# A change to a kernel

A Trainium2 kernel in Tile. Each change is traced through the code before it is run; then its result is given, and at the end why.

## The inputs

From the reference program:

~~~python
D_MODEL = 1024
BATCH = 1
SEQ = 512
DEPTH = 1
PLE_DIM = 256
GLA_HEADS = 4
GLA_DK = D_MODEL // 8
GLA_DV = D_MODEL // 4
GLA_GATE_RANK = 16
GLA_GATE_TAU = 16.0
GLA_CHUNK = 64
MOBA_HEADS = 8
MOBA_DH = D_MODEL // 8
MOBA_BLOCK = 256
MOBA_TOPK = 3
MOBA_QCHUNK = 32
D_FF = 4 * D_MODEL
EPS = 1e-6
IN_SPLITS = (
    GLA_HEADS * GLA_DK,
    GLA_HEADS * GLA_DK,
    GLA_HEADS * GLA_DV,
    GLA_GATE_RANK,
    GLA_HEADS * GLA_DV,
    MOBA_HEADS * MOBA_DH,
    MOBA_HEADS * MOBA_DH,
    MOBA_HEADS * MOBA_DH,
    D_MODEL,
    D_MODEL,
)
N_IN = sum(IN_SPLITS)
kernel_name = 'hybrid_gla_moba_gated_block'
_drawn_inputs = setup_inputs
def setup_inputs(seed: int = 0) -> dict:
    key = jax.random.key(seed)
    ks = jax.random.split(key, 20)
    def nrm(k, shape, fan_in, scale=1.0):
        return jax.random.normal(k, shape, jnp.float32) * (scale * fan_in ** -0.5)
    def gain(k, shape):
        return 1.0 + 0.05 * jax.random.normal(k, shape, jnp.float32)
    return {
        'x': jax.random.normal(ks[0], (BATCH, SEQ, D_MODEL), jnp.float32),
        'p': jax.random.normal(ks[1], (DEPTH, BATCH, SEQ, PLE_DIM), jnp.float32),
        'norm_mix': gain(ks[2], (DEPTH, D_MODEL)),
        'w_in': nrm(ks[3], (DEPTH, D_MODEL, N_IN), D_MODEL),
        'gla_gate_w2': nrm(ks[4], (DEPTH, GLA_GATE_RANK, GLA_HEADS * GLA_DK), GLA_GATE_RANK),
        'gla_gate_b': 0.1 * jax.random.normal(ks[5], (DEPTH, GLA_HEADS * GLA_DK), jnp.float32),
        'gla_out_norm': gain(ks[6], (DEPTH, GLA_HEADS, GLA_DV)),
        'moba_q_norm': gain(ks[7], (DEPTH, MOBA_DH)),
        'moba_k_norm': gain(ks[8], (DEPTH, MOBA_DH)),
        'w_branch_a': nrm(ks[9], (DEPTH, GLA_HEADS * GLA_DV, D_MODEL), GLA_HEADS * GLA_DV),
        'w_branch_b': nrm(ks[10], (DEPTH, MOBA_HEADS * MOBA_DH, D_MODEL), MOBA_HEADS * MOBA_DH),
        'w_out': nrm(ks[11], (DEPTH, D_MODEL, D_MODEL), D_MODEL, 0.5),
        'norm_mlp': gain(ks[12], (DEPTH, D_MODEL)),
        'w_up': nrm(ks[13], (DEPTH, D_MODEL, D_FF), D_MODEL),
        'w_down': nrm(ks[14], (DEPTH, D_FF, D_MODEL), D_FF, 0.5),
        'norm_ple': gain(ks[15], (DEPTH, D_MODEL)),
        'w_ple_gate': nrm(ks[16], (DEPTH, D_MODEL, D_MODEL), D_MODEL),
        'w_ple': nrm(ks[17], (DEPTH, PLE_DIM, D_MODEL), PLE_DIM, 0.5),
    }
def setup_inputs(seed=0):
    import zlib
    import numpy as np
    out = dict(_drawn_inputs(seed))
    spreads = {}
    factors = {'norm_mix': 3.034,
     'gla_gate_w2': 3.316,
     'gla_gate_b': 7.771,
     'gla_out_norm': 6.732,
     'moba_q_norm': 8.0,
     'moba_k_norm': 8.0,
     'norm_ple': 200.0,
     'norm_mlp': 7.497,
     'p': 5.672,
     'w_ple_gate': 8.0,
     'w_ple': 5.676}
    for name, (base, spread) in spreads.items():
        noise = np.random.default_rng([zlib.crc32(name.encode()), seed]).standard_normal(out[name].shape)
        drawn = base * np.exp(spread * noise) if base else spread * noise
        out[name] = __import__('jax').numpy.asarray(drawn.astype(out[name].dtype))
    for name, factor in factors.items():
        out[name] = (out[name] * factor).astype(out[name].dtype)
    return out
~~~

## The kernel

This version passes the check below.

~~~python
from contextlib import ExitStack
import concourse.bass as bass
import concourse.tile as tile
from concourse import mybir
from concourse._compat import with_exitstack
from concourse.masks import make_identity
F32 = mybir.dt.float32
F32R = mybir.dt.float32r
AF = mybir.ActivationFunctionType
ALU = mybir.AluOpType
PSUM = bass.MemoryType.PSUM
P = 128
T = 512
D = 1024
KT = D // P
NT = T // P
EPS = 1e-6
MH = 8
GH = 4
QSCALE = float(P) ** -0.5
C_MIX, C_MLP, C_PLE, C_ON, C_Q, C_K, C_B, NCOL = 0, 8, 16, 24, 32, 33, 34, 38
N_MQK, N_GQK, N_GR, N_GA, N_GB = 0, 16, 24, 32, 40
@with_exitstack
def kernel_body(ctx: ExitStack, tc: tile.TileContext, xT, pT, w_in, w_val, w_glr, w2, cols,
                      w_a, w_b, w_out, w_up, w_down, w_gate, w_ple, outT):
    nc = tc.nc
    const = ctx.enter_context(tc.tile_pool(name="const", bufs=1))
    big = ctx.enter_context(tc.tile_pool(name="big", bufs=1))
    wp = ctx.enter_context(tc.tile_pool(name="wp", bufs=3))
    tmp = ctx.enter_context(tc.tile_pool(name="tmp", bufs=2))
    accp = ctx.enter_context(tc.tile_pool(name="acc", bufs=2, space=PSUM))
    auxp = ctx.enter_context(tc.tile_pool(name="aux", bufs=6, space=PSUM))
    ctx.enter_context(tc.manual_schedule())
    uid = [0]
    def nm(s):
        uid[0] += 1
        return f"{s}_{uid[0]}"
    def f32(ap):
        return ap.bitcast(F32)
    def slot(tag, shape, dt=F32):
        return big.tile(shape, dt, tag=tag, name=nm(tag))
    ATT0 = 5
    NWARM = 8
    BUFS = {"e": 3, "s": 1}
    WHI, WLO = 5, 4
    def tt(tag, dt=F32):
        return tmp.tile([P, T], dt, tag=tag, name=nm(tag), bufs=BUFS.get(tag, 2))
    def bank(pool=auxp, tag="aux"):
        return pool.tile([P, T], F32, tag=tag, name=nm(tag))
    def c3(a):
        return a.rearrange("p (n c) -> p n c", c=P)
    V, A, G, PE = nc.vector, nc.scalar, nc.gpsimd, nc.tensor
    A.preload_act_table_set("natural_log_exp_and_others")
    col = const.tile([P, NCOL], F32, name="col")
    A.dma_start(out=col, in_=cols)
    def split(hi, lo, src, eng=None):
        A.activation(hi, src, AF.Copy)
        (eng or V).tensor_tensor(lo, src, f32(hi), ALU.subtract)
    def scaled_split(hi, lo, x, g):
        A.activation(hi, x, AF.Copy, scale=g)
        V.scalar_tensor_tensor(lo, x, g, f32(hi), ALU.mult, ALU.subtract)
    def mm3(ps, a, b, start=True, stop=True):
        PE.matmul(ps, a[0], b[0], start=start, stop=False)
        PE.matmul(ps, a[0], b[1], start=False, stop=False)
        PE.matmul(ps, a[1], b[0], start=False, stop=stop)
    jobs = []
    def spawn(gen, wait=0):
        jobs.append([gen, wait])
    def tick():
        due = []
        for j in list(jobs):
            if j[1] > 0:
                j[1] -= 1
            else:
                due.append(j)
        while due:
            again = []
            for j in due:
                try:
                    n = next(j[0])
                except StopIteration:
                    jobs.remove(j)
                    continue
                if n:
                    j[1] = n - 1
                else:
                    again.append(j)
            due = again
    def once(f):
        f()
        yield 1
    stream, raws, ready = [], [], []
    fetched = [0]
    def fetch():
        if fetched[0] < len(stream):
            src = stream[fetched[0]]
            fetched[0] += 1
            if src.shape[2] == 16:
                raw = wp.tile(list(src.shape), F32, tag="rawg", name=nm("rawg"), bufs=1)
                nc.sync.dma_start(out=raw, in_=src)
                raws.append((raw, None))
                return
            hi = wp.tile(list(src.shape), F32R, tag="whi", name=nm("whi"), bufs=WHI)
            G.dma_start(out=hi, in_=src)
            raws.append((hi, src))
    def halves(hi, lo, src, eng=None):
        A.activation(hi, src, AF.Copy)
        yield 0
        (eng or V).tensor_tensor(lo, src, f32(hi), ALU.subtract)
    def low_rank(g1, g2, raw):
        g1, g2 = (g.rearrange("p k (n c) -> p k n c", c=16) for g in (g1, g2))
        for i in range(0, 8, 2):
            A.activation(g1[:, :, i], raw, AF.Copy)
            A.activation(g2[:, :, i], raw, AF.Copy)
        yield 0
        for i in range(0, 8, 2):
            V.tensor_tensor(g1[:, :, i + 1], raw, f32(g1[:, :, i]), ALU.subtract)
            V.tensor_scalar(g2[:, :, i + 1], raw, 0.0, None, ALU.mult)
    def lower_half(hi, lo, src):
        A.activation(lo, f32(hi), AF.Copy, scale=-1.0)
        yield 0
        G.dma_start(out=lo, in_=src, accum_op=ALU.add)
    def convert():
        if raws:
            x, src = raws.pop(0)
            lo = wp.tile([P, KT, P] if src is None else list(src.shape), F32R, tag="wlo",
                         name=nm("wlo"), bufs=WLO)
            if src is None:
                hi = wp.tile([P, KT, P], F32R, tag="whi", name=nm("whi"), bufs=WHI)
                job = low_rank(hi, lo, x)
            else:
                hi = x
                job = lower_half(hi, lo, src)
            ready.append((hi, lo))
            jobs.insert(0, [job, 0])
            fetch()
    def gemm_fm(n, act, evac, nu=1):
        for i in range(n):
            ps = bank(accp, "acc")
            for u in range(nu):
                w = ready.pop(0)
                for half in range(2):
                    for k in range(4 * half, 4 * half + 4):
                        mm3(ps, (w[0][:, k], w[1][:, k]), act(8 * u + k),
                            u == 0 and k == 0, u == nu - 1 and k == KT - 1)
                    if half:
                        convert()
                    tick()
            evac(i, ps)
    def gemm_tm(act, evac, first=None):
        ps = [bank(accp, "acc"), bank(accp, "acc"), bank(), bank()]
        for u in range(4):
            w = first(u) if first else ready.pop(0)
            order = [(k, m) for k in range(2) for m in range(NT)]
            if u == 3:
                order = [(k, m) for m in range(NT) for k in range(2)]
            for j, (k, m) in enumerate(order):
                a = act(2 * u + k)
                ms = slice(m * P, (m + 1) * P)
                mm3(ps[m], (a[0][:, ms], a[1][:, ms]), (w[0][:, k], w[1][:, k]),
                    u == 0 and k == 0, u == 3 and k == 1)
                if j == 3 or j == 7:
                    if j == 7:
                        convert()
                    tick()
                if u == 3 and k == 1:
                    evac(m, ps[m])
    def kt_of(hi, lo):
        return lambda k: (hi[:, k], lo[:, k])
    for g in range(2):
        for u in range(4):
            stream.append(w_val[g, u])
    for i in range(N_GQK):
        stream.append(w_in[i, 0])
    stream.append(w_glr)
    for g in range(2, 4):
        for u in range(4):
            stream.append(w_val[g, u])
    for i in range(N_GQK, N_GB):
        stream.append(w_in[i, 0])
        if i == N_GA + 7:
            stream += [w_a[j, 0] for j in range(8)]
    stream += [w_in[N_GB + j, 0] for j in range(8)]
    stream += [w_b[j, 0] for j in range(8)] + [w_out[j, 0] for j in range(8)]
    for half in range(2):
        stream += [w_up[16 * half + j, 0] for j in range(16)]
        stream += [w_down[j, 2 * half + u] for j in range(8) for u in range(2)]
    stream += [w_ple[0]] + [w_gate[j, 0] for j in range(8)] + [w_ple[1]]
    ident = const.tile([P, P], F32, name="ident")
    make_identity(nc, ident)
    onef = const.tile([P, P], F32, name="onef")
    G.memset(onef, 1.0)
    ones = {}
    for n in (D, P, 256):
        ones[n] = const.tile([P, P], F32R, name=f"ones{n}")
        V.tensor_scalar(ones[n], onef, 1.0 / n, None, ALU.mult)
    pre = bank()
    for _ in range(NWARM):
        PE.matmul(pre, ones[P], ones[P].rearrange("p (o c) -> p o c", o=1).to_broadcast([P, NT, P]),
                  start=True, stop=True)
    epsc = const.tile([P, 1], F32, name="epsc")
    V.memset(epsc, EPS)
    dist = const.tile([P, T], F32, name="dist")
    G.iota(dist, pattern=[[-1, T]], base=T - P, channel_multiplier=1,
           allow_small_or_imprecise_dtypes=True)
    G.affine_select(dist, dist, pattern=[[-1, T]], compare_op=ALU.is_ge, fill=1e36,
                    base=T - P, channel_multiplier=1)
    gq = const.tile([P, 1], F32, name="gq")
    gk = const.tile([P, 1], F32, name="gk")
    gon = const.tile([P, 8], F32, name="gon")
    def gains():
        V.tensor_scalar(gq, col[:, C_Q:C_Q + 1], 0.5 * QSCALE, None, ALU.mult)
        V.tensor_scalar(gk, col[:, C_K:C_K + 1], -0.5, None, ALU.mult)
        V.tensor_scalar(gon, col[:, C_ON:C_ON + 8], -0.5, None, ALU.mult)
    def mean_sq(sh, sl, n):
        ps = bank()
        PE.matmul(ps, ones[n], sh, start=True, stop=False)
        PE.matmul(ps, ones[n], sl, start=False, stop=True)
        return ps
    def rsqrt_m2(ps):
        y, w = tt("y"), tt("w")
        A.activation(y, ps, AF.Ln, bias=epsc)
        A.activation(y, y, AF.Exp, scale=-0.5)
        A.activation(w, y, AF.Square)
        yield 0
        V.scalar_tensor_tensor(w, ps, EPS, w, ALU.add, ALU.mult)
        V.scalar_tensor_tensor(y, w, -3.0, y, ALU.add, ALU.mult)
        return y
    def norm_end(r, s):
        sh, sl = tt("qh", F32R), tt("ql", F32R)
        split(sh, sl, s)
        yield 1
        ps = mean_sq(sh, sl, D)
        yield 1
        y = yield from rsqrt_m2(ps)
        V.tensor_scalar(r, y, -0.5, None, ALU.mult)
    def add_square(s, x, k):
        if k == 0:
            A.activation(s, x, AF.Square)
        else:
            q = tt("q2")
            A.activation(q, x, AF.Square)
            V.tensor_tensor(s, s, q, ALU.add)
    x0 = slot("a6", [P, KT, T])
    h_hi = slot("a0", [P, KT, T], F32R)
    h_lo = slot("a1", [P, KT, T], F32R)
    h = kt_of(h_hi, h_lo)
    R = const.tile([P, T], F32, tag="R", name="R0")
    rtok = const.tile([P, NT], F32, name="rtok")
    def load_x(k):
        nc.sync.dma_start(out=x0[:, k], in_=xT[:, k])
    first_w = []
    for u in range(2):
        raw = slot(f"c{u}", [P, 2, 512])
        hi = wp.tile([P, 2, 512], F32R, tag="whi", name=nm("whi"), bufs=WHI)
        lo = wp.tile([P, 2, 512], F32R, tag="wlo", name=nm("wlo"), bufs=WLO)
        for k in range(2):
            nc.sync.dma_start(out=raw[:, k], in_=stream[u][:, k])
            load_x(2 * u + k)
        first_w.append((raw, hi, lo))
    fetched[0] = 2
    load_x(4)
    load_x(5)
    fetch()
    load_x(6)
    load_x(7)
    def split_x(k):
        scaled_split(h_hi[:, k], h_lo[:, k], x0[:, k], col[:, C_MIX + k:C_MIX + k + 1])
    def split_first(u, k):
        raw, hi, lo = first_w[u]
        split(hi[:, k], lo[:, k], raw[:, k])
        split_x(2 * u + k)
    split_first(0, 0)
    split_first(0, 1)
    def first(u):
        if u == 0:
            split_first(1, 0)
            split_first(1, 1)
            fetch()
            return first_w[0][1:]
        if u == 1:
            split_x(4)
            split_x(5)
            return first_w[1][1:]
        if u == 2:
            split_x(6)
            split_x(7)
            gains()
        return ready.pop(0)
    def first_norm():
        s = tt("s")
        for k in range(KT):
            add_square(s, x0[:, k], k)
            if k % 2:
                yield 1
        yield from norm_end(R, s)
        yield 1
        pt = bank()
        for i in range(NT):
            PE.transpose(pt[:, i * P:(i + 1) * P], R[:, i * P:(i + 1) * P], ident)
        yield 1
        V.tensor_copy(rtok, c3(pt)[:, :, 0])
        yield 4
        for i in range(NT):
            V.tensor_scalar(v[:, i], v[:, i], rtok[:, i:i + 1], None, ALU.mult)
            yield 1
    v = slot("a2", [P, NT, D])
    def v_evac(g):
        def f(m, ps):
            A.activation(v[:, m, g * T:(g + 1) * T], ps, AF.Copy)
        return f
    spawn(first_norm(), 6)
    gemm_tm(h, v_evac(0), first)
    gemm_tm(h, v_evac(1))
    ob_hi = slot("a4", [P, KT, T], F32R)
    ob_lo = slot("a5", [P, KT, T], F32R)
    qk = {}
    def qk_norm(hd, e, g, i):
        q2, sh, sl = tt("q2"), tt("qh", F32R), tt("ql", F32R)
        A.activation(q2, e, AF.Square)
        A.activation(sh, q2, AF.Copy)
        yield 0
        G.tensor_tensor(sl, q2, f32(sh), ALU.subtract)
        yield 1
        ps = mean_sq(sh, sl, P)
        yield 1
        y = yield from rsqrt_m2(ps)
        V.scalar_tensor_tensor(y, e, g, y, ALU.mult, ALU.mult)
        yield 1
        if i == 0:
            qk[hd] = slot(f"c{hd % 2}", [P, 4, T], F32R)
        yield from halves(qk[hd][:, i], qk[hd][:, i + 1], y, G)
    def qk_evac(i, ps):
        hd, isk = i // 2, i % 2
        e = tt("e")
        V.tensor_tensor(e, ps, R, ALU.mult)
        spawn(qk_norm(hd, e, gk if isk else gq, 2 * isk))
        if isk:
            spawn(attention(hd), ATT0)
    def attention(hd):
        qh, ql, kh, kl = (qk[hd][:, i] for i in range(4))
        ali = tt("s")
        V.tensor_scalar(ali, dist, 2.0 ** -(hd + 1), None, ALU.mult)
        vs = slot(f"v{hd % 2}", [P, 2, NT, P], F32R)
        split(vs[:, 0], vs[:, 1], v[:, :, hd * P:(hd + 1) * P], G)
        def score(i, ps, c):
            n = (i + 1) * P
            qs = slice(i * P, n)
            mm3(ps[:, c:c + n], (qh[:, qs], ql[:, qs]), (kh[:, :n], kl[:, :n]))
            return ps[:, c:c + n]
        def lower(i, sc):
            n = (i + 1) * P
            t = p[:, i, :n]
            mn = tmp.tile([P, 1], F32, tag="mn", name=nm("mn"), bufs=4)
            sm = tmp.tile([P, 1], F32, tag="sm", name=nm("sm"), bufs=4)
            V.tensor_tensor_reduce(t, sc, ali[:, T - n:], 1.0, 3e38, ALU.add, ALU.min, mn)
            return t, mn, sm
        def soften(t, mn, sm):
            A.activation(t, t, AF.Exp, bias=mn, scale=-1.0, accum_out=sm)
        def normalise(t, mn, sm):
            V.reciprocal(sm, sm)
            V.tensor_scalar(t, t, sm, None, ALU.mult)
        b0, b1 = bank(), bank()
        s3 = score(3, b0, 0)
        s2 = score(2, b1, 0)
        s0 = score(0, b1, 3 * P)
        yield 1
        p = slot(f"c{2 + hd % 2}", [P, NT, T])
        ts = [lower(*z) for z in ((3, s3), (2, s2), (0, s0))]
        b0 = bank()
        s1 = score(1, b0, 0)
        yield 0
        for t in ts:
            soften(*t)
        yield 1
        t1 = lower(1, s1)
        for t in ts:
            normalise(*t)
        yield 0
        soften(*t1)
        yield 1
        normalise(*t1)
        yield 1
        def turn(b, ps, c):
            for i in range(b, NT):
                PE.transpose(ps[:, c + (i - b) * P:c + (i - b + 1) * P], p[:, i, b * P:(b + 1) * P], ident)
            return ps[:, c:c + (NT - b) * P]
        b0, b1 = bank(), bank()
        p0 = turn(0, b0, 0)
        p1 = turn(1, b1, 0)
        p3 = turn(3, b1, 3 * P)
        yield 1
        pt = slot("a6", [P, 2 * NT, T], F32R)
        pth, ptl = pt[:, :NT], pt[:, NT:]
        for b, x in ((0, p0), (1, p1), (3, p3)):
            A.activation(pth[:, b, b * P:], x, AF.Copy)
        b0 = bank()
        p2 = turn(2, b0, 0)
        yield 0
        for b, x in ((0, p0), (1, p1), (3, p3)):
            V.tensor_tensor(ptl[:, b, b * P:], x, f32(pth[:, b, b * P:]), ALU.subtract)
        yield 1
        yield from halves(pth[:, 2, 2 * P:], ptl[:, 2, 2 * P:], p2)
        yield 1
        po = bank()
        for b in range(NT):
            s = slice(b * P, T)
            mm3(po[:, s], (vs[:, 0, b], vs[:, 1, b]), (pth[:, b, s], ptl[:, b, s]), b == 0, b == NT - 1)
        yield 1
        yield from halves(ob_hi[:, hd], ob_lo[:, hd], po)
    def load_w2():
        nonlocal w2s
        raw, w2s = tt("q2"), tt("qh", F32R)
        nc.sync.dma_start(out=raw, in_=w2)
        yield 3
        A.activation(w2s, raw, AF.Copy)
        yield 0
        V.tensor_tensor(w2s[64:96], raw[64:96], f32(w2s[64:96]), ALU.subtract)
    w2s = None
    spawn(load_w2(), 24)
    gemm_fm(16, h, qk_evac)
    ps = bank(accp, "acc")
    w = ready.pop(0)
    for half in range(2):
        for k in range(4 * half, 4 * half + 4):
            PE.matmul(ps, w[0][:, k], h_hi[:, k], start=k == 0, stop=False)
            PE.matmul(ps, w[1][:, k], h_lo[:, k], start=False, stop=k == KT - 1)
        if half:
            convert()
        tick()
    glf, glr = tt("e"), tt("ql", F32R)
    V.tensor_tensor(glf, ps, R, ALU.mult)
    def split_glr():
        A.activation(glr, glf, AF.Copy)
        yield 0
        V.tensor_tensor(glr[32:64], glf[32:64], f32(glr[32:64]), ALU.subtract)
    spawn(split_glr())
    gates = {}
    gv = aTs = Ss = None
    def gla_gate(hd):
        pz = bank()
        PE.matmul(pz, w2s[:, hd * P:(hd + 1) * P], glr, start=True, stop=True)
        yield 1
        E = slot(f"c{hd}", [P, 4, T])
        eq, ek, ei, el = (E[:, i] for i in range(4))
        B, dd, ls = ei, ek, eq
        bc = col[:, C_B + hd:C_B + hd + 1]
        A.activation(ls, pz, AF.Abs, bias=bc)
        V.tensor_scalar(el, pz, bc, 0.0, ALU.add, ALU.min)
        A.activation(ls, ls, AF.Exp, scale=-1.0)
        A.activation(ls, ls, AF.Ln, bias=1.0)
        yield 1
        V.tensor_tensor(el, el, ls, ALU.subtract)
        for c in range(NT):
            s = slice(c * P, (c + 1) * P)
            V.tensor_tensor_scan(B[:, s], onef, el[:, s], 0.0, ALU.mult, ALU.add)
        yield 1
        B3 = c3(B)
        V.tensor_tensor(c3(dd), B3, B3[:, :, P // 2 - 1:P // 2].to_broadcast([P, NT, P]), ALU.subtract)
        V.tensor_tensor(c3(el), B3, B3[:, :, P - 1:P].to_broadcast([P, NT, P]), ALU.subtract)
        yield 1
        it = 1.0 / 16.0
        A.activation(eq, dd, AF.Exp, scale=it)
        A.activation(ek, dd, AF.Exp, scale=-it)
        A.activation(ei, B, AF.Exp, scale=it)
        A.activation(el, el, AF.Exp, scale=-it)
        dec = tmp.tile([P, NT, 1], F32, tag="dec", name=nm("dec"), bufs=4)
        V.tensor_copy(dec, c3(ei)[:, :, P - 1:P])
        gates[hd] = E, dec
    def gates_job():
        for hd in range(GH):
            spawn(gla_gate(hd))
            yield 2
    def gv_evac(g):
        def f(m, ps):
            nonlocal gv
            if gv is None:
                gv = slot("a2", [P, NT, D])
            dst = gv[:, m, g * T:(g + 1) * T]
            if m % 2:
                V.tensor_scalar(dst, ps, rtok[:, m:m + 1], None, ALU.mult)
            else:
                A.activation(dst, ps, AF.Copy, scale=rtok[:, m:m + 1])
        return f
    def gla_evac(i, ps):
        hd, isk = i // 2, i % 2
        E = gates[hd][0]
        e = tt("e")
        a, b = (E[:, 1], E[:, 3]) if isk else (E[:, 0], E[:, 2])
        V.scalar_tensor_tensor(e, ps, 1.0 if isk else QSCALE, R, ALU.mult, ALU.mult)
        V.tensor_tensor(a, a, e, ALU.mult)
        G.tensor_tensor(b, b, e, ALU.mult)
        if isk:
            spawn(gla(hd), 1)
    def gla(hd):
        E, dec = gates[hd]
        qx, kx, qi, kl = (E[:, i] for i in range(4))
        nonlocal aTs, Ss
        if aTs is None:
            aTs, Ss = slot("v0", [P, 2, T]), slot("v1", [P, NT - 1, 256])
        aT = aTs[:, hd % 2]
        pa = bank()
        for c in range(NT):
            s = slice(c * P, (c + 1) * P)
            PE.matmul(pa[:, s], kx[:, s], qx[:, s], start=True, stop=True)
        pt = bank()
        for c in range(NT - 1):
            s = slice(c * P, (c + 1) * P)
            PE.transpose(pt[:, s], kl[:, s], ident)
        yield 1
        A.activation(aT, pa, AF.Copy)
        yield 0
        G.affine_select(c3(aT), c3(aT), pattern=[[0, NT], [1, P]], compare_op=ALU.is_ge, fill=0.0,
                        base=0, channel_multiplier=-1)
        klt = tt("s")
        n = (NT - 1) * P
        A.activation(klt[:, :n], pt[:, :n], AF.Copy)
        yield 1
        pk = [bank(), bank()]
        kv = []
        for c in range(NT - 1):
            kv.append(pk[c // 2][:, (c % 2) * 256:(c % 2 + 1) * 256])
            PE.matmul(kv[c], klt[:, c * P:(c + 1) * P], gv[:, c, hd * 256:(hd + 1) * 256],
                      start=True, stop=True)
        yield 1
        S = [Ss[:, c] for c in range(NT - 1)]
        A.activation(S[0], kv[0], AF.Copy)
        for c in range(1, NT - 1):
            V.scalar_tensor_tensor(S[c], S[c - 1], dec[:, c], kv[c], ALU.mult, ALU.add)
        yield 1
        po = []
        for e in range(2):
            po.append(bank())
            for c in range(NT):
                s = slice(c * P, (c + 1) * P)
                PE.matmul(po[e][:, s], gv[:, c, hd * 256 + e * P:hd * 256 + (e + 1) * P],
                          aT[:, s], start=True, stop=c == 0)
                if c:
                    PE.matmul(po[e][:, s], S[c - 1][:, e * P:(e + 1) * P], qi[:, s],
                              start=False, stop=True)
            yield 1
        s0, s1 = tt("q2"), tt("q2")
        A.activation(s0, po[0], AF.Square)
        A.activation(s1, po[1], AF.Square)
        for e in range(2):
            A.activation(o[:, 2 * hd + e], po[e], AF.Copy)
        yield 0
        V.tensor_tensor(s0, s0, s1, ALU.add)
        yield 1
        sh, sl = tt("qh", F32R), tt("ql", F32R)
        yield from halves(sh, sl, s0)
        yield 1
        ps = mean_sq(sh, sl, 256)
        yield 1
        y = yield from rsqrt_m2(ps)
        for e in range(2):
            i = 2 * hd + e
            V.scalar_tensor_tensor(o[:, i], o[:, i], gon[:, i:i + 1], y, ALU.mult, ALU.mult)
    o = slot("a6", [P, KT, T])
    spawn(gates_job(), 1)
    for g in range(2):
        gemm_tm(h, gv_evac(g))
    gemm_fm(8, h, gla_evac)
    oa = [None, None]
    def gr_evac(i, ps):
        e = tt("e")
        V.tensor_tensor(e, ps, R, ALU.mult)
        def rest():
            yield 1
            if oa[i // 4] is None:
                oa[i // 4] = [slot(t, [P, 4, T], F32R) for t in (("c0", "c1"), ("c2", "c3"))[i // 4]]
            y = tt("y")
            A.activation(y, e, AF.Sigmoid)
            yield 0
            V.tensor_tensor(y, y, e, ALU.mult)
            V.tensor_tensor(y, y, o[:, i], ALU.mult)
            yield 1
            hi, lo = oa[i // 4]
            yield from halves(hi[:, i % 4], lo[:, i % 4], y)
        spawn(rest())
    gemm_fm(8, h, gr_evac)
    def gate(box):
        def f(i, ps):
            if not box:
                box.append(slot("a2", [P, KT, T]))
            s = box[0][:, i]
            V.tensor_tensor(s, ps, R, ALU.mult)
            A.activation(s, s, AF.Sigmoid)
        return f
    ga, gb, yp = [], [], []
    def branch_a(i, ps):
        if not yp:
            yp.append(slot("a6", [P, KT, T]))
        V.tensor_tensor(yp[0][:, i], ps, ga[0][:, i], ALU.mult)
    gemm_fm(8, h, gate(ga))
    gemm_fm(8, lambda k: (oa[k // 4][0][:, k % 4], oa[k // 4][1][:, k % 4]), branch_a)
    x1h = [slot(f"c{g}", [P, 4, T]) for g in range(2)]
    for g in range(2):
        nc.sync.dma_start(out=x1h[g], in_=xT[:, 4 * g:4 * g + 4])
    x1 = [x1h[i // 4][:, i % 4] for i in range(KT)]
    gemm_fm(8, h, gate(gb))
    y_hi = slot("a0", [P, KT, T], F32R)
    y_lo = slot("a1", [P, KT, T], F32R)
    def branch_b(i, ps):
        e = tt("e")
        V.tensor_tensor(e, ps, gb[0][:, i], ALU.mult)
        V.tensor_tensor(e, e, yp[0][:, i], ALU.add)
        split(y_hi[:, i], y_lo[:, i], e)
    gemm_fm(8, kt_of(ob_hi, ob_lo), branch_b)
    h2_hi = slot("a4", [P, KT, T], F32R)
    h2_lo = slot("a5", [P, KT, T], F32R)
    R1 = const.tile([P, T], F32, tag="R", name="R1")
    s1 = tt("s")
    def out_evac(i, ps):
        V.tensor_tensor(x1[i], ps, x1[i], ALU.add)
        scaled_split(h2_hi[:, i], h2_lo[:, i], x1[i], col[:, C_MLP + i:C_MLP + i + 1])
        add_square(s1, x1[i], i)
        if i == KT - 1:
            spawn(norm_end(R1, s1))
    gemm_fm(8, kt_of(y_hi, y_lo), out_evac)
    h3_hi = h3_lo = s2 = R2 = None
    for half in range(2):
        ff = [slot(t, [P, KT, T], F32R) for t in ("a0", "a1", "a2", "a6")]
        def ff_of(k, ff=ff):
            return ff[2 * (k // 8)][:, k % 8], ff[2 * (k // 8) + 1][:, k % 8]
        def up_evac(i, ps, half=half, ff_of=ff_of):
            e = tt("e")
            if half or i:
                V.scalar_tensor_tensor(e, ps, 0.0, R1, ALU.max, ALU.mult)
            else:
                A.activation(e, ps, AF.Relu)
            def rest():
                if not half and not i:
                    yield 2
                    V.tensor_tensor(e, e, R1, ALU.mult)
                A.activation(e, e, AF.Square)
                split(*ff_of(i), e)
            spawn(rest())
        def down_evac(i, ps, half=half):
            nonlocal h3_hi, h3_lo, s2, R2
            V.tensor_tensor(x1[i], ps, x1[i], ALU.add)
            if not half:
                return
            if i == 0:
                h3_hi = slot("a4", [P, KT, T], F32R)
                h3_lo = slot("a5", [P, KT, T], F32R)
                R2 = const.tile([P, T], F32, tag="R", name="R2")
                s2 = tt("s")
            scaled_split(h3_hi[:, i], h3_lo[:, i], x1[i], col[:, C_PLE + i:C_PLE + i + 1])
            add_square(s2, x1[i], i)
            if i == KT - 1:
                spawn(norm_end(R2, s2))
        gemm_fm(16, kt_of(h2_hi, h2_lo), up_evac)
        gemm_fm(8, ff_of, down_evac, nu=2)
        if not half:
            p_raw = slot("c2", [P, 2, T])
            p_hl = slot("c3", [P, 4, T], F32R)
            nc.sync.dma_start(out=p_raw, in_=pT)
            spawn(once(lambda: split(p_hl[:, :2], p_hl[:, 2:], p_raw)), 12)
    mid = slot("a0", [P, KT, T])
    def gemm_ple(evac, n=4):
        w = ready.pop(0)
        for i in range(n):
            ps = bank(accp, "acc")
            ms = slice(i * P, (i + 1) * P)
            for k in range(2):
                mm3(ps, (w[0][:, k, ms], w[1][:, k, ms]), (p_hl[:, k], p_hl[:, 2 + k]), k == 0, k == 1)
            if i == 3:
                convert()
            if i % 2:
                tick()
            evac(i, ps)
        return w
    def finish(i, e):
        V.tensor_tensor(e, e, x1[i], ALU.add)
        nc.sync.dma_start(out=outT[i * P:(i + 1) * P], in_=e)
    def ple0(i, ps):
        A.activation(mid[:, i], ps, AF.Copy)
    def ple_gate(i, ps):
        e = tt("e") if i < 4 else mid[:, i]
        V.tensor_tensor(e, ps, R2, ALU.mult)
        A.activation(e, e, AF.Sigmoid)
        def rest():
            V.tensor_tensor(e, e, mid[:, i], ALU.mult)
            finish(i, e)
        if i < 4:
            spawn(once(rest))
    def ple1(i, ps):
        e = mid[:, 4 + i]
        V.tensor_tensor(e, e, ps, ALU.mult)
        finish(4 + i, e)
    def ple_last(w):
        for c in range(2):
            s = slice(c * 256, (c + 1) * 256)
            ps = bank(accp, "acc")
            ms = slice(3 * P, 4 * P)
            for k in range(2):
                mm3(ps[:, :256], (w[0][:, k, ms], w[1][:, k, ms]), (p_hl[:, k, s], p_hl[:, 2 + k, s]),
                    k == 0, k == 1)
            e = mid[:, KT - 1, s]
            V.tensor_tensor(e, e, ps[:, :256], ALU.mult)
            V.tensor_tensor(e, e, x1[KT - 1][:, s], ALU.add)
            nc.sync.dma_start(out=outT[(KT - 1) * P:, s], in_=e)
    gemm_ple(ple0)
    gemm_fm(8, kt_of(h3_hi, h3_lo), ple_gate)
    ple_last(gemm_ple(ple1, 3))
def _columns(w):
    import numpy as np
    K, N = w.shape
    return np.ascontiguousarray(w.reshape(K // D, KT, P, N // P, P).transpose(3, 0, 2, 1, 4))
def _rows(w):
    import numpy as np
    K, N = w.shape
    return np.ascontiguousarray(w.reshape(K // 256, 2, P, N // T, T).transpose(3, 0, 2, 1, 4))
def kernel(**inputs):
    import numpy as np
    import concourse.bacc as bacc
    from concourse.bass_utils import run_bass_kernel_spmd
    a = {k: np.asarray(v) for k, v in inputs.items()}
    def kt(m):
        return np.ascontiguousarray(m.reshape(-1, P, m.shape[1]).transpose(1, 0, 2))
    w = a["w_in"][0]
    blocks = []
    for q, k, n in ((3088, 4112, MH), (0, 512, GH)):
        for hd in range(n):
            blocks += [w[:, q + P * hd:q + P * (hd + 1)], w[:, k + P * hd:k + P * (hd + 1)]]
    blocks += [w[:, 2064:3088], w[:, 6160:8208]]
    def vec(m):
        return m.reshape(-1, P).T
    arrays = {
        "xT": kt(a["x"][0].T),
        "pT": kt(a["p"][0, 0].T),
        "w_in": _columns(np.concatenate(blocks, axis=1)),
        "w_val": _rows(np.concatenate([w[:, 5136:6160], w[:, 1024:2048]], axis=1)),
        "w_glr": kt(w[:, 2048:2064]),
        "w2": np.concatenate([a["gla_gate_w2"][0]] * 6 + [np.zeros((32, T), np.float32)]),
        "cols": np.ascontiguousarray(np.concatenate(
            [vec(a["norm_mix"][0]), vec(a["norm_mlp"][0]), vec(a["norm_ple"][0]),
             vec(a["gla_out_norm"][0]), vec(a["moba_q_norm"][0]), vec(a["moba_k_norm"][0]),
             vec(a["gla_gate_b"][0])], axis=1)),
        "w_a": _columns(a["w_branch_a"][0]),
        "w_b": _columns(a["w_branch_b"][0]),
        "w_out": _columns(a["w_out"][0]),
        "w_up": _columns(a["w_up"][0]),
        "w_down": _columns(a["w_down"][0]),
        "w_gate": _columns(a["w_ple_gate"][0]),
        "w_ple": _rows(a["w_ple"][0])[:, 0],
    }
    nc = bacc.Bacc("TRN2", target_bir_lowering=False, num_devices=1)
    args = [nc.dram_tensor(f"in_{n}_dram", m.shape, F32, kind="ExternalInput").ap()
            for n, m in arrays.items()]
    args.append(nc.dram_tensor("out_0_dram", (D, T), F32, kind="ExternalOutput").ap())
    with tile.TileContext(nc) as tc:
        kernel_body(tc, *args)
    r = run_bass_kernel_spmd(nc, [{f"in_{n}_dram": m for n, m in arrays.items()}], core_ids=[0])
    return np.ascontiguousarray(r.results[0]["out_0_dram"].T).reshape(1, T, D)
~~~

## The check

Each version is built for the chip and then run in the instruction-level simulator with its race detector on. The run must end, and the outputs must be finite and agree with the reference within bounds. A version can fail by a data race, a semaphore race, a deadlock, NaN or inf, wrong values, a read of memory that it has not written, or a refusal by the build. The simulator fills memory that was never written with NaN and refuses most reads of bytes that still belong to an earlier tile. Tile gives a tile its slot at its first write; tiles of one tag take their slots in the order in which the code first writes them, while other ready work may be reordered; a deadlock over slots is found when the kernel is built.

## Change 1, to the kernel above

~~~diff
--- before.py
+++ after.py
@@ -91,6 +91,7 @@
         yield 1
     stream, raws, ready = [], [], []
     fetched = [0]
+    ahead = [0]
     def fetch():
         if fetched[0] < len(stream):
             src = stream[fetched[0]]
@@ -133,7 +134,12 @@
                 job = lower_half(hi, lo, src)
             ready.append((hi, lo))
             jobs.insert(0, [job, 0])
-            fetch()
+            ahead[0] += 1 if src is None else 0
+            if src is None:
+                return
+            for _ in range(1 + ahead[0]):
+                fetch()
+            ahead[0] = 0
     def gemm_fm(n, act, evac, nu=1):
         for i in range(n):
             ps = bank(accp, "acc")
@@ -259,11 +265,10 @@
             load_x(2 * u + k)
         first_w.append((raw, hi, lo))
     fetched[0] = 2
-    load_x(4)
-    load_x(5)
-    fetch()
-    load_x(6)
-    load_x(7)
+    for k in range(4, KT):
+        load_x(k)
+    for _ in range(3):
+        fetch()
     def split_x(k):
         scaled_split(h_hi[:, k], h_lo[:, k], x0[:, k], col[:, C_MIX + k:C_MIX + k + 1])
     def split_first(u, k):
@@ -276,11 +281,11 @@
         if u == 0:
             split_first(1, 0)
             split_first(1, 1)
-            fetch()
             return first_w[0][1:]
         if u == 1:
             split_x(4)
             split_x(5)
+            convert()
             return first_w[1][1:]
         if u == 2:
             split_x(6)
~~~

### Trace

1. Hunks in order.
 - `ahead = [0]`: a Python counter, no buffer.
 - `convert`: for the one `src is None` item (`w_glr`) it returns without a fetch. The next call fetches `1 + ahead[0]` times. Touches tags `whi`, `rawg` and the order on the G queue.
 - Start-up: `load_x(4..7)` come first, then three `fetch()` calls instead of one (items 2, 3, 4; tag `whi`, 5 slots).
 - `first(0)` loses its `fetch()`.
 - `first(1)` gains `convert()`, before the matmuls of unit 1. Touches `raws`, `ready`, `wlo` (4 slots), `whi`.

2. Start-up by hand. Units 0 and 1 use `first_w`. `fetched[0] = 2`, then items 2, 3, 4 go into `raws` and write three `whi` tiles. `split_first(0,0)` writes hi0 and `split_first(1,0)` writes hi1: five tiles. The end of unit 0 runs `convert()`: pop 2, ready [2], fetch 5. `first(1)`: pop 3, ready [2,3], fetch 6. End of unit 1: pop 4, fetch 7. Unit 2 takes `ready.pop(0)` = item 2, the correct one, because `u == 2` falls to the same return. End of unit 2: pop 5, fetch 8. Steady state: at the end of unit n, convert n+3 and fetch n+6. The earlier version converted n+2 and fetched n+4. The weight order is unchanged.

3. Does `whi` overflow? After the fetch at the end of unit n, items n+1 to n+6 are live: six for five slots. Fetch 5 can take hi0's slot, released by unit 0. Fetch 6 has items 1, 2, 3, 4, 5 ahead of it and must wait for hi1, whose readers are the matmuls of unit 1, later in the code. So each later fetch parks G until unit n+1 has finished on PE. This is legal only if nothing PE needs before that point sits behind the fetch on G. A slot is taken at first write while other ready work may proceed, so PE's matmuls are not themselves held by the parked DMA.

4. Are the weights' own lower halves behind it? `jobs.insert(0, [job, 0])`, then `fetch()`, then `tick()` runs `G.dma_start(out=lo, in_=src, accum_op=ALU.add)`. Lower(n+3) follows fetch n+6 and waits for unit n+1. Unit n+3 is its first reader. Unit n+2 needs lower(n+2), behind fetch n+5, which waits for unit n. At the start lower(2) follows fetch 5 (waits for unit 0) and is used by unit 2. Lower(3) follows fetch 6 (waits for unit 1) and is used by unit 3. No cycle. This assumes that a freed slot is given out, not the oldest-written one. Strict rotation would give fetch 5 the slot of item 2 and close a cycle through lower(2), but release goes with each tile's accessors.

5. `wlo`: conversion n+3 at the end of unit n has n+1, n+2 live and n just read. That makes four with n+3, so it uses n-1's slot. At `first(1)`: lo 0, 1, 2, 3, exactly four. Closed by `WLO` = 4.

6. Jobs that put G work between the fetch and a PE reader. Ticks alternate: a mid tick, then an end tick right after `convert()`.
 - `qk_norm`: `G.tensor_tensor(sl, ...)` runs at mid i+1, parked until unit i+1 ends. `mean_sq` is issued at the end of i+1, after those matmuls. Order holds.
 - The `halves(..., y, G)` call: its G part is at the end of i+2, parked until unit i+3 ends. `attention` waits `ATT0` = 5 ticks and scores at the end of i+3. Holds, with nothing to spare: a score one tick earlier, at mid i+3, would lock.
 - `split(vs[:, 0], vs[:, 1], ..., G)` runs with the scores. `po` reads it seven ticks later.

7. `gla_evac` issues `G.tensor_tensor(b, b, e, ALU.mult)` after the fetch at the end of n, so it is parked until unit n+1 ends. Could the transposes of `kl` come before? `spawn(gla(hd), 1)` skips mid n+1 and runs at the end of n+1, after unit n+1. The `affine_select` there waits for unit n+2, and its reader `aT[:, s]` in `po` comes three ticks later, at the end of n+3. Both close.

8. Do A or V block through a reused slot that G still reads? `q2` has two buffers. Job i's is freed after unit i+1, and its next claimant is at mid i+3. While `load_w2` holds one (tick 24 to 27), the claimant at mid 13 needs the tile read by G at mid 12, freed after unit 12. `y` of job i is read by G until unit i+3 ends, and its slot is claimed at mid i+4. With `w2s` holding one `qh`, the `sh` claimed at mid 14 needs the one used at mid 13, freed after unit 13 and its `mean_sq`. `e` has three buffers: e_n is read by G after unit n+1 and claimed at evac n+3. None waits on a unit not yet passed.

9. The `w_glr` item is number 24 (8 + 16). It is fetched at the end of unit 18 into `rawg` on sync, taking no `whi`. End of 19: fetch 25, live 20, 21, 22, 23, 25. End of 20: fetch 26, live 21, 22, 23, 25, 26. End of 21: convert 24 with no fetch. hi24 joins 22, 23, 25, 26, which is five, in unit 21's slot. `A.activation(g1...)` therefore waits only for matmuls already ahead on PE. A fetch 27 here would have taken that slot and left A waiting for unit 22, so the `return` matters.

10. End of 22: `ahead[0]` is 1, so fetch 27 and 28 are issued. Item 27 takes unit 22's slot and 28 waits for unit 23. End of 23: fetch 29 waits for unit 24. The steady state resumes, and `ready` keeps two or more items. At the stream's end `if fetched[0] < len(stream)` and `if raws` stop both; all items are converted in order.

11. After the GLA heads G carries only fetches and lower halves, so step 4 covers the up, down (`nu=2`, one item per unit) and PLE parts. `w_val` and `w_ple` tiles are [P, 2, 512], 4096 bytes per partition, like [P, 8, 128]; no space grows.

12. Data hazards. The Trainium skill's DMA page, "DMA: Bandwidth & Descriptors", says two DMAs on one queue are not ordered and that a dependent one needs the completion semaphore. The accumulate into `lo` has a different destination from the fetch and depends on A's write, which Tile tracks by tile. A fetch into a reused slot carries the release wait on PE's last matmul and on A's read of that hi. The new `convert()` in `first(1)` reads item 3, written by its fetch under the same tile. No value, access pattern or dtype changes.

13. Weighing. No wrong value, unwritten read or illegal operand follows. The only serious risk is a slot deadlock, since six `whi` tiles are asked of five slots at every unit and G is parked each time. Every traced PE reader of later G work comes after the unit whose end frees the slot. Among the tightest is the score at the end of i+3, closed by `spawn(attention(hd), ATT0)`. The residual doubt is how the builder treats a claim whose release is later in the code, and steps 3 and 4 depend on it. The forecast is a pass, with deadlock the main alternative.

Verdict before the run: it passes the check (chance of passing: 66 in 100).

### Result

The version passed the check. It also gave the right result on a Trainium2 chip.

## Why change 1 passed

A near version deadlocked:

~~~text
DeadlockException: Deadlock detected!
Tile whi_281_1497 (needed by I-1500, InstActivation from kernel.py::113) is waiting for a slot of tag 'whi' of pool 'wp' (bufs=5); all of that tag's slots are held by whi_172_1017, whi_199_1124, whi_239_1309, whi_254_1390, whi_282_1498.
If the tiles on a line above must be live at the same time, raise bufs= for their tag or give some of them another tag.
  line 752, in kernel: with tile.TileContext(nc) as tc:
~~~

From that version to this one:

~~~diff
--- before.py
+++ after.py
@@ -92,4 +92,5 @@
     stream, raws, ready = [], [], []
     fetched = [0]
+    ahead = [0]
     def fetch():
         if fetched[0] < len(stream):
@@ -134,5 +135,10 @@
             ready.append((hi, lo))
             jobs.insert(0, [job, 0])
-            fetch()
+            ahead[0] += 1 if src is None else 0
+            if src is None:
+                return
+            for _ in range(1 + ahead[0]):
+                fetch()
+            ahead[0] = 0
     def gemm_fm(n, act, evac, nu=1):
         for i in range(n):
~~~

The easiest place to break is the conversion of `w_glr`, item 24. It is fetched into `rawg`, so its `whi` tile is first written only by `low_rank` on the scalar queue. At the end of unit 21, items 22, 23, 25 and 26 hold four `whi` slots, and unit 21 frees the fifth. `convert` queues the job with `jobs.insert(0, [job, 0])`, but a `fetch()` there is written before `tick()` runs it.

In the near version item 27 therefore took that slot. The message fits: whi_281_1497, needed by an InstActivation, waits while whi_282_1498 and four older tiles hold the tag. The activation then needs unit 22 to finish. The cycle likely closes through head 3's attention. Its `halves(pth[:, 2, 2 * P:], ...)` copy follows on the scalar queue in the same tick, and `po` reads it on the tensor queue between the two halves of unit 22. The message does not name that pair.

`if src is None: return` lets the activation take unit 21's slot. `for _ in range(1 + ahead[0])` makes up the fetch one unit later, when only the G queue waits. The slot rule (first write takes the slot) comes from the check's text, the full tag from the message, and the in-order scalar queue from `tc.manual_schedule()` in the kernel.

The trace in hindsight. The forecast was right. Step 9 decided it: a fetch of item 27 there "would have taken that slot and left A waiting for unit 22". It stopped short of the closing path through `po`.

Step 13 is false in "six `whi` tiles are asked of five slots at every unit and G is parked each time". At the end of unit 0 the set is 1 to 5, at the end of unit 18 it is 19 to 23, and step 9 itself counts five at the ends of units 19, 20 and 21. Step 3's claim that each later fetch parks G until unit n+1 has finished fails there too. The fetch of item 24 at the end of unit 18 goes to `rawg` on the sync queue, fetches 25 and 26 at the ends of units 19 and 20 take the slot that unit n itself frees, and the end of unit 21 fetches nothing.

The result settles the doubt in steps 3 and 4 over how the builder treats a claim released later in the code. Steps 3 and 4 rested on that guess.

To carry over. When a prefetch is deepened to fill every slot of a tag, find the item whose tile is first written by a compute engine, and check that no prefetch written just before it takes the last free slot while later work on that engine feeds the matmuls that must free the next one.
